# A change to a kernel

A Trainium2 kernel in raw Bass. Each change is traced through the code before it is run; then its result is given, and at the end why.

## The inputs

From the reference program:

~~~python
D_MODEL = 1024
BATCH = 1
SEQ = 2048
DEPTH = 1
D_MIX = D_MODEL
GROUP_W = D_MIX // 4
HEAD_DIM = 64
SC_WIDTH = GROUP_W
SC_KERNEL = 3
CF_WIDTH = GROUP_W
CF_KERNEL = 31
POOL_WIDTH = GROUP_W
POOL_WINDOWS = (2, 4, 8, 16)
POOL_GROUPS = len(POOL_WINDOWS)
POOL_GW = POOL_WIDTH // POOL_GROUPS
NSA_HEADS = GROUP_W // HEAD_DIM
NSA_KV_DIM = HEAD_DIM
CMP_BLOCK = 32
CMP_STRIDE = 16
CMP_HIDDEN = 256
SLC_BLOCK = 64
SLC_TOPN = 16
WIN = 512
Q_BLOCK = 128
ROPE_THETA = 10000.0
N_EXPERTS = 16
N_GROUPS = 4
EXPERTS_PER_GROUP = N_EXPERTS // N_GROUPS
TOPK_GROUP = 1
TOP_K = 2
D_EXPERT = 512
MOE_BLOCK = 256
DN_ALPHA = (2 * DEPTH) ** 0.25
DN_BETA = (8 * DEPTH) ** -0.25
LN_EPS = 1e-5
NEG = -1e30
FORCE = 1e4
IN_WIDTH = sum(IN_SIZES)
kernel_name = "hymba_style_conv_pool_nsa_moe_deepnorm"
~~~

The reference program's inputs, by name, type and shape:

~~~text
x: float32 [1, 2048, 1024]
w_in: float32 [1, 1024, 2188]
conv_a_w: float32 [1, 3, 256]
conv_b_w: float32 [1, 31, 256]
conv_b_b: float32 [1, 256]
cf_ln_g: float32 [1, 256]
cf_ln_b: float32 [1, 256]
pool_w: float32 [1, 4, 64, 64]
pool_scale: float32 [1, 256]
cmp_pe_k: float32 [1, 32, 64]
cmp_pe_v: float32 [1, 32, 64]
cmp_k_w1: float32 [1, 2048, 256]
cmp_k_w2: float32 [1, 256, 64]
cmp_v_w1: float32 [1, 2048, 256]
cmp_v_w2: float32 [1, 256, 64]
w_out: float32 [1, 1024, 1024]
ln1_g: float32 [1, 1024]
ln1_b: float32 [1, 1024]
ln2_g: float32 [1, 1024]
ln2_b: float32 [1, 1024]
router_w: float32 [1024, 16]
router_bias: float32 [16]
moe_w_gate: float32 [1, 16, 1024, 512]
moe_w_up: float32 [1, 16, 1024, 512]
moe_w_down: float32 [1, 16, 512, 1024]
~~~

## The kernel

This version passes the check below. Parts that the changes do not touch are left out, as marked.

~~~python
from contextlib import ExitStack
import numpy as np
import concourse.bass as bass
import concourse.mybir as mybir
F32 = mybir.dt.float32
BF16 = mybir.dt.bfloat16
F32R = mybir.dt.float32r
I32 = mybir.dt.int32
ACT = mybir.ActivationFunctionType
ALU = mybir.AluOpType
AX = mybir.AxisListType
P = 128
SEQ, D = 2048, 1024
KD = D // P
TC = 512
NCH = SEQ // TC
NT = SEQ // P
GW = 256
HD = 64
NH = 4
CK, AK = 31, 3
HB, HA, HC = CK - 1, AK - 1, 16
NCMP = (SEQ - 32) // 16 + 1
CHID = 256
NSEL = SEQ // 64
WT = 4
NE, DE = 16, 512
ALPHA = 2.0 ** 0.25
EPS = 1e-5
NEG = -1e30
FORCE = 1e4
USED = -3e38
NB = (2 * SEQ + NE * (P - 1)) // P + 1
NB += NB % 2
M_BG0, M_BV0, M_BG1, M_BV1, M_KC, M_KS, M_Q0, M_Q1, M_C0, M_C1 = range(10)
M_AC0, M_AH0, M_AB0, M_AC1, M_AH1, M_AB1 = range(10, 16)
NM = 16
NTM = 140
MJ = NM + 2
NBANK = 6
def column_tiles():
    r = lambda a, n=P: list(range(a, a + n))
    o_b, o_c, o_h, o_val, o_gate, o_p, o_q, o_kc = 0, 256, 512, 768, 1024, 1280, 1536, 1792
    vc, ks, vs, kw, vw, g = (o_kc + 64 * n for n in range(1, 7))
    tiles = [r(o_gate), r(o_val), r(o_gate + P), r(o_val + P), r(o_kc, 64) + r(vc, 64), r(ks, 64) + r(kw, 64),
             r(o_q), r(o_q + P), r(o_p), r(o_p + P),
             r(o_c), r(o_h), r(o_b), r(o_c + P), r(o_h + P), r(o_b + P)]
    return tiles, r(vs, 64) + r(vw, 64) + r(g, 12)
CH_A, CH_B, CH_BB, CH_G, CH_BE, CH_PS, CH_IW, CH_EPS = 0, 6, 68, 70, 72, 74, 76, 78
NCHAN = 79
C_PERM, C_MEAN, C_ID, C_ONE, C_TRIU = 0, P, 2 * P, 3 * P, 4 * P
C_VALID = 5 * P
C_KEEP = C_VALID + 4
C_ADD = C_KEEP + 64
C_EW = C_ADD + 64
C_GW = C_EW + 16
C_K128 = C_GW + 4
C_LT = C_K128 + 16
C_BIDX = C_LT + 256
C_TOK = C_BIDX + 64
C_PT = C_TOK + 16
NCONST = C_PT + 2 * NCH * 16
K_ID, K_TRI, K_WIN, K_CMP = 0, P, P + 512, P + 1024
NMASK = K_CMP + 256
def shape_constants():
# ... lines 66 to 110 left out
    ang = (np.arange(SEQ, dtype=np.float32)[None] * np.tile(inv, 4)[:, None]).astype(np.float32)
# ... lines 112 to 116 left out
    def rest(branch, i, k0, r, slot):
        g = 4 // r
        return [(branch, i, h, g, k0, r, slot, "tri") for h in range(0, NH, g)]
    def n_slc(i):
        return i // 4 + 1
# ... lines 122 to 135 left out
def hybrid_layer(nc, a, out):
# ... lines 137 to 142 left out
    x1_dram = nc.dram_tensor("x1_rows", (SEQ, D), F32).ap()
    y_dram = nc.dram_tensor("expert_rows", (NB * P, D), F32).ap()
    slot_dram = nc.dram_tensor("slot_token", ((NB + 1) * P, 1), I32).ap()
    with ExitStack() as ctx:
        sem_ = {}
        def sem(name):
            sem_[name] = ctx.enter_context(nc.semaphore(name))
            return sem_[name]
        ARENA = 55764
        ARENA_AT = -(-nc.sbuf_base // 32) * 32
        ctx.enter_context(nc.sbuf_tensor("arena", [P, ARENA], F32))
        top, carved = [0], []
        def carve(*shape, at=None, dtype=F32):
            n = int(np.prod(shape))
            if at is None:
                at = top[0]
                top[0] += -(-n // 8) * 8
            assert at + n <= ARENA, (at, n)
            v = nc.alloc_sbuf_tensor_at(f"at{at}_{len(carved)}", [P, n], dtype, offset=ARENA_AT + 4 * at)[:, :]
            carved.append(at)
            if len(shape) == 2:
                v = v.rearrange("p (a b) -> p a b", a=shape[0])
            if len(shape) == 3:
                v = v.rearrange("p (a b c) -> p a b c", a=shape[0], b=shape[1])
            return v
        def carve_parts(*shape, at=None):
            return carve(*shape, at=at, dtype=F32R)
        consts = carve(NCONST)
        chan = carve(NCHAN)
        masks = ctx.enter_context(nc.sbuf_tensor("masks", [P, NMASK], BF16))
        gates = carve(NT, 12)
        dest_w = carve(2, NT)
        dest_i = ctx.enter_context(nc.sbuf_tensor("dest_i", [P, 2, NT], I32))
        tok_i = ctx.enter_context(nc.sbuf_tensor("tok_i", [P, NT], I32))
        tables = ctx.enter_context(nc.sbuf_tensor("tables", [1, 3, 64], I32))
        PERSIST = top[0]
        yT = carve(KD, SEQ)
        QS = carve_parts(NH, SEQ)
        QR = carve(2, SEQ)
        AT_K = top[0]
        KS, KW = carve(SEQ), carve(SEQ)
        KSL, KWL = (carve_parts(SEQ, at=AT_K + n * SEQ) for n in range(2))
        VS = carve(NT, 65)
        VW = carve(NT, 65)
        TEMP = top[0]
        KC2 = yT[:, 6, :]
        VC2 = yT[:, 7, :]
        xT = [carve(KD, TC) for _ in range(2)]
        wt = [carve(KD, P) for _ in range(2)]
        w_tm = carve(KD, NTM)
        cs = carve(2, TC)
        stage = [carve(TC) for _ in range(4)]
        cpad = [carve(HC + TC) for _ in range(2)]
        bpad = [carve(HB + TC) for _ in range(2)]
        apad = [carve(HA + TC) for _ in range(2)]
        s_a, s_b = carve(HC + TC), carve(HC + TC)
        pd = [yT[:, 7, n * TC:(n + 1) * TC] for n in range(2)]
        pool_w = carve(2, P)
        t1, t2 = (yT[:, 7, n * TC:(n + 1) * TC] for n in (2, 3))
        sd = s_a[:, 0:TC]
        t2r = t2.bitcast(F32R)
        top[0] = TEMP
        w1 = [carve(16, CHID) for _ in range(2)]
        KSH, KWH = (carve_parts(SEQ, at=TEMP + n * SEQ) for n in range(2))
        w2 = carve(2, 2, P)
        pe2 = carve(2, 16)
        hT = [carve(2, P) for _ in range(2)]
        hbias = carve(4)
        kct = carve(2, P)
# ... lines 212 to 215 left out
        OB = [carve(NH, 7, 65) for _ in range(2)]
        nmx = [carve(NH, 8) for _ in range(2)]
        small = carve(16, 32)
        psm = carve(132)
        imp = [carve(NSEL) for _ in range(2)]
        yrow = [carve(GW) for _ in range(2)]
        qmask = carve(P)[0:NSEL, :].bitcast(BF16).rearrange("p (a b) -> p a b", a=2)
        top[0] = TEMP
        carve(KD // 2, D)
        w_outa = carve(KD // 2, D)
        w_outb = carve(KD // 2, D, at=PERSIST + KD * SEQ)
        xrow = [carve(D) for _ in range(2)]
        rrow = [carve(D) for _ in range(2)]
        x1row = [carve(D) for _ in range(2)]
        x1T = [carve(KD, P) for _ in range(2)]
        ln_g, ln_b = carve(D), carve(D)
        rw = carve(KD, NE)
        bst = [carve(16) for _ in range(2)]
        lgt = carve(NT, NE)
        aff = carve(NT, NE)
        top[0] = PERSIST
        rt = [carve(NT, NE) for _ in range(14)]
        r4 = [carve(NT, 4) for _ in range(8)]
        r1 = [carve(NT) for _ in range(8)]
        cnt16 = carve(4, NE)
        cmp256 = carve(NE, NE)
        tb = [carve(64, NE) for _ in range(3)]
        tb1 = [carve(64) for _ in range(3)]
        rbias = carve(NE)
        zero_i = ctx.enter_context(nc.sbuf_tensor("zero_i", [P, NB + 1], I32))
        top[0] = PERSIST
        WE = KD * DE * 2 + 4 * D
        wx = carve(2, WE)
        xg = [carve(D) for _ in range(2)]
        xgT = [carve(KD, P) for _ in range(2)]
        hrow = [carve(DE) for _ in range(2)]
        hTm = [carve(4, P) for _ in range(2)]
        yrw = [carve(D) for _ in range(2)]
        idx = [ctx.enter_context(nc.sbuf_tensor(f"idx{u}", [P, 1], I32)) for u in range(2)]
        ln2_g, ln2_b = carve(D), carve(D)
        top[0] = PERSIST
        ya = [carve(D) for _ in range(2)]
        yb = [carve(D) for _ in range(2)]
        xr = [carve(D) for _ in range(2)]
        fin = [carve(D) for _ in range(2)]
        b6 = [carve(16) for _ in range(2)]
        bank = [ctx.enter_context(nc.psum_tensor(f"bank{n}", [P, 512], F32)) for n in range(8)]
        C = lambda at, n: consts[:, at:at + n]
        ident = C(C_ID, P)
        for n in ("const_in", "chan_in", "mask_in", "mask_ready", "tm_in", "x_in", "w_in", "cs_in",
                  "tile_made", "tile_out", "zeroed", "stage_free", "cpad_free", "rope_made", "sp_made",
                  "free6", "free7", "conv_made", "pool_d", "cent", "squared", "std", "zed", "dve_step",
                  "w_in0", "w_in1", "x_in0", "x_in1", "xr_in0", "xr_in1", "g_in0", "g_in1", "ysto0", "ysto1", "idx0", "idx1",
                  "ya_in0", "ya_in1", "xr6_in0", "xr6_in1", "out60", "out61", "r6", "c6", "p6", "mk_in",
                  "yc_done", "yb_done", "p1_pe", "p1_act", "p1_dve",
                  "cw_in", "k_high", "k_low", "shifted", "ch_made", "ch_out", "cc_made", "cc_out",
                  "s_made", "max_made", "prob_made", "t_made", "pt_made", "o_made", "o_out", "pn_made",
                  "mk_made", "mkT_made", "mask_rows", "d_made", "f_made", "y_made", "yT_made", "yT_out",
                  "cd_step", "wo_in", "ln_in", "xr_in", "mix_made", "mix_used", "sq_in", "sq_out", "norm_made",
                  "x1_made", "x1_sto0", "x1_sto1", "xt_made", "xt_out", "lg_made", "lg_out",
                  "route_in", "aff_made", "oh_made", "cum_made", "dest_made", "zero_made", "slot_zero",
                  "slot_stored", "tab_made",
                  "we_in", "blk_seed", "idx_in", "g_in", "gx_made", "gx_out", "gu_made", "act_made", "h_made", "ht_made", "ht_out",
                  "dn_made", "dn_outa", "dn_outd", "y_stored", "blk_done",
                  "l2_in", "y6_in", "y6_r", "s6_in", "s6_out", "n6", "fin6", "stats6"):
            sem(n)
        S = sem_
        block = ctx.enter_context(nc.Block())
        @block.sync
        def _(sp):
            sp.dma_start(consts, a["consts"]).then_inc(S["const_in"], 16)
            sp.dma_start(yT[:, 6, 0:NMASK], a["masks"]).then_inc(S["mk_in"], 16)
            sp.dma_start(chan, a["chan"]).then_inc(S["chan_in"], 16)
            sp.dma_start(pool_w[:, :, :], a["pool_w"]).then_inc(S["chan_in"], 16)
            sp.dma_start(w_tm[:, :, :], a["w_tm"]).then_inc(S["tm_in"], 16)
            with sp.Fori(0, NCH // 2) as cc:
                for u in range(2):
                    c = cc * 2 + u
                    sp.wait_ge(S["tile_made"], MJ * c + 1)
                    sp.dma_start(xT[u][:, :, :], a["xT"][bass.ds(c, 1), :, :].rearrange("a p n -> (a p) n")
                                 ).then_inc(S[f"x_in{u}"], 16)
                    sp.wait_ge(S["rope_made"], 3 * c + 1)
                    sp.dma_start(cs[:, :, :], a["cs"][bass.ds(c, 1), :, :].rearrange("a p n -> (a p) n")
                                 ).then_inc(S["cs_in"], 16)
                    for m in range(NM):
                        before = MJ * c + m - 1 if m >= 2 else MJ * c + m - 3
                        sp.wait_ge(S["tile_made"], before + MJ + 1)
                        sp.dma_start(wt[m % 2][:, :, :], a["w_in"][m]).then_inc(S[f"w_in{m % 2}"], 16)
            sp.wait_ge(S["tile_made"], MJ * NCH + MJ + 1)
            sp.wait_ge(S["yb_done"], 2 * NCH)
            for n in range(2):
                sp.dma_start(w1[n][:, :, :], a["cmp_w1"][n]).then_inc(S["cw_in"], 16)
            sp.dma_start(w2[:, :, :, :], a["cmp_w2"]).then_inc(S["cw_in"], 16)
            sp.dma_start(pe2[:, :, :], a["cmp_pe"]).then_inc(S["cw_in"], 16)
            sp.wait_ge(S["ch_made"], 4)
            sp.dma_start(w_outa[:, :, :], a["w_out"][0]).then_inc(S["wo_in"], 16)
            sp.wait_ge(S["s_made"], len(units))
            sp.dma_start(w_outb[:, :, :], a["w_out"][1]).then_inc(S["wo_in"], 16)
            sp.wait_ge(S["yT_out"], NT)
            sp.dma_start(ln_g, a["ln1_g"][None, :].to_broadcast((P, D))).then_inc(S["ln_in"], 16)
            sp.dma_start(ln_b, a["ln1_b"][None, :].to_broadcast((P, D))).then_inc(S["ln_in"], 16)
            sp.dma_start(rw[:, :, :], a["router_w"]).then_inc(S["ln_in"], 16)
            for t in range(NT):
                if t >= 2:
                    sp.wait_ge(S["mix_used"], 2 * (t - 1))
                sp.dma_start(xrow[t % 2], a["x"][t * P:(t + 1) * P, :]).then_inc(S[f"xr_in{t % 2}"], 16)
            sp.wait_ge(S["zero_made"], 1)
            sp.dma_start(slot_dram.rearrange("(p n) o -> p (n o)", p=P), zero_i[:, :]).then_inc(S["slot_zero"], 16)
            sp.wait_ge(S["lg_out"], NT)
            sp.dma_start(rbias, a["router_bias"][None, :].to_broadcast((P, NE))).then_inc(S["route_in"], 16)
            sp.wait_ge(S["tab_made"], 1)
            sp.dma_start(ln2_g, a["ln2_g"][None, :].to_broadcast((P, D))).then_inc(S["l2_in"], 16)
            sp.dma_start(ln2_b, a["ln2_b"][None, :].to_broadcast((P, D))).then_inc(S["l2_in"], 16)
            for e in range(NE):
                if e >= 1:
                    sp.wait_ge(S["we_in"], 48 * e)
                if e >= 2:
                    done = sp.value_load(tables[0:1, 1, e - 2:e - 1], min_val=0, max_val=NB)
                    sp.wait_ge(S["blk_done"], done + 1)
                for n in range(3):
                    sp.dma_start(wx[:, e % 2, n * KD * DE:(n + 1) * KD * DE], a["w_exp"][e, n]
                                 ).then_inc(S["we_in"], 16)
            with sp.Fori(0, NT // 2) as tt:
                for u in range(2):
                    t = tt * 2 + u
                    sp.wait_ge(S["r6"], t + 1)
                    sp.dma_start(xr[u], x1_dram[bass.ds(t * P, P), :]).then_inc(S[f"xr6_in{u}"], 16)
            sp.wait_ge(S["out60"], 8 * NT + 16)
            sp.wait_ge(S["out61"], 8 * NT + 16)
        @block.tensor
        def _(pe):
            pe.sem_inc(S["tile_made"], MJ + 1)
            pe.wait_ge(S["const_in"], 16)
            pe.wait_ge(S["chan_in"], 32)
            pe.wait_ge(S["tm_in"], 16)
            def special(b, free, value, out_, lhs_rhs):
                pe.wait_ge(S[free], value)
                for n, (l, r) in enumerate(lhs_rhs):
                    mm = pe.matmul(out_, l, r, start=(n == 0), stop=(n == len(lhs_rhs) - 1))
                mm.then_inc(S["sp_made"], 1)
            with pe.Fori(0, NCH // 2) as cc:
                for u in range(2):
                    c = cc * 2 + u
                    cols = bass.ds(c * TC, TC)
                    for j in range(MJ):
                        if j == 0:
                            pe.wait_ge(S[f"x_in{u}"], 16 * cc + 16)
                        pe.wait_ge(S["tile_out"], MJ * c + j + 1)
                        ps = bank[j % NBANK]
                        if j < NM:
# ... lines 366 to 369 left out
                        else:
                            for s in range(2):
                                tok = (j - NM) * 2 + s
                                for k in range(KD):
                                    mm = pe.matmul(ps[:, s * NTM:(s + 1) * NTM], xT[u][:, k, tok * P:(tok + 1) * P],
                                                   w_tm[:, k, :], start=(k == 0), stop=(k == KD - 1))
                        mm.then_inc(S["tile_made"], 1)
                        if j == M_C0:
                            pe.wait_ge(S["tile_out"], MJ * c + NBANK + M_KS + 1)
                            special(6, "free6", 4 * c + 1, bank[6][:], [(C(C_PERM, P), stage[0])])
                        if j == M_C1:
                            pe.wait_ge(S["tile_out"], MJ * c + NBANK + M_Q0 + 1)
                            special(7, "free7", 3 * c + 1, bank[7][:], [(C(C_PERM, P), QR[:, 0, cols])])
                        if j == M_AC0:
                            pe.wait_ge(S["tile_out"], MJ * c + NBANK + M_Q1 + 1)
                            special(6, "free6", 4 * c + 2, bank[6][:], [(C(C_PERM, P), QR[:, 1, cols])])
                        if j == M_AH0:
# ... lines 387 to 496 left out
            def turn_mask(i):
                pe.wait_ge(S["mk_made"], i - 7)
                pe.wait_ge(S["yT_out"], rows[0])
                pe.transpose(bank[7][0:NSEL, 0:P], imp[0], ident).then_inc(S["mkT_made"], 1)
                turned[0] += 1
            def turn_rows(i):
                pe.wait_ge(S["y_made"], i + 1)
                if turned[0]:
                    pe.wait_ge(S["mask_rows"], turned[0])
                if i:
                    pe.wait_ge(S["yT_out"], i)
                rows[0] += 1
                for m in range(2):
                    mm = pe.transpose(bank[7][:, 256 + m * P:256 + (m + 1) * P], yrow[i % 2][:, m * P:(m + 1) * P], ident)
                mm.then_inc(S["yT_made"], 1)
            N = len(units)
# ... lines 513 to 527 left out
            def mix(t):
                if t >= 2:
                    pe.wait_ge(S["mix_used"], 2 * (t - 1))
                for m in range(2):
                    for k in range(KD):
                        mm = pe.matmul(bank[2 * (t % 2) + m][:], yT[:, k, t * P:(t + 1) * P],
                                       (w_outa, w_outb)[k // 4][:, k % 4, m * 512:(m + 1) * 512], start=(k == 0), stop=(k == KD - 1))
                mm.then_inc(S["mix_made"], 1)
            def turn_x1(t):
                pe.wait_ge(S["x1_made"], t + 1)
                if t >= 1:
                    pe.wait_ge(S["xt_out"], 2 * t)
                for k in range(KD):
                    mm = pe.transpose(bank[4 + k // 4][:, (k % 4) * P:(k % 4 + 1) * P], x1row[t % 2][:, k * P:(k + 1) * P], ident)
                mm.then_inc(S["xt_made"], 1)
            def logits(t):
                pe.wait_ge(S["xt_out"], 2 * (t + 1))
                if t >= 1:
                    pe.wait_ge(S["lg_out"], t)
                for k in range(KD):
                    mm = pe.matmul(bank[6][:, 0:NE], x1T[t % 2][:, k, :], rw[:, k, :], start=(k == 0), stop=(k == KD - 1))
                mm.then_inc(S["lg_made"], 1)
            for t in range(NT + 2):
                if t < NT:
# ... lines 552 to 554 left out
                if t >= 2:
                    logits(t - 2)
            pe.wait_ge(S["oh_made"], 1)
            oh = rt[0][:, :, :].rearrange("p a b -> p (a b)")
            pe.matmul(bank[0][:, 0:256], C(C_TRIU, P), oh, start=True, stop=True)
            pe.matmul(bank[1][:, 0:256], C(C_ONE, P), oh, start=True, stop=True).then_inc(S["cum_made"], 1)
            pe.wait_ge(S["tab_made"], 1)
            def turn_in(b, u, half_b=0):
                pe.wait_ge(S[f"g_in{u}"], 16 * (b // 2 if isinstance(b, int) else half_b) + 16)
                pe.wait_ge(S["gx_out"], 2 * b + 1)
                for k in range(KD):
                    mm = pe.transpose(bank[k // 4][:, (k % 4) * P:(k % 4 + 1) * P], xg[u][:, k * P:(k + 1) * P], ident)
                mm.then_inc(S["gx_made"], 1)
            pe.sem_inc(S["blk_done"], 1)
            pe.sem_inc(S["ht_made"], 2)
            turn_in(0, 0)
            with pe.Fori(0, NB // 2) as bb:
                for u in range(2):
                    b = bb * 2 + u
                    e = pe.value_load(tables[0:1, 0, bass.ds(b, 1)], min_val=0, max_val=NE - 1)
                    half = pe.value_load(tables[0:1, 2, bass.ds(b, 1)], min_val=0, max_val=1)
                    pe.wait_ge(S["we_in"], e * 48 + 48)
                    pe.wait_ge(S["gx_out"], 2 * b + 3)
                    pe.wait_ge(S["h_made"], b + 1)
# ... lines 579 to 603 left out
        def _(act):
# ... lines 605 to 607 left out
            def apart():
                act.wait_ge(S["zeroed"], 1)
            with act.Fori(0, NCH // 2) as cc:
                for u in range(2):
# ... lines 612 to 615 left out
                    def copy_out(j):
                        ps = bank[j % NBANK]
                        if j not in slot:
                            apart()
                        act.wait_ge(S["tile_made"], MJ * c + MJ + 1 + j + 1)
                        if j in slot:
                            s, v = slot[j]
# ... lines 623 to 716 left out
            N = len(units)
# ... lines 718 to 734 left out
            for t in range(NT + 1):
# ... lines 736 to 739 left out
                if t >= 1:
                    q = t - 1
                    act.wait_ge(S["xt_made"], q + 1)
                    if q >= 2:
                        act.wait_ge(S["lg_made"], q - 1)
                    for m in range(2):
                        act.activation(x1T[q % 2][:, 4 * m:4 * m + 4, :].rearrange("p a b -> p (a b)"), bank[4 + m][:],
                                       ACT.Copy).then_inc(S["xt_out"], 1)
                if t >= 2:
                    q = t - 2
                    act.wait_ge(S["lg_made"], q + 1)
                    act.activation(lgt[:, q, :], bank[6][:, 0:NE], ACT.Copy).then_inc(S["lg_out"], 1)
            act.wait_ge(S["lg_made"], NT)
            act.activation(lgt[:, NT - 1, :], bank[6][:, 0:NE], ACT.Copy).then_inc(S["lg_out"], 1)
            act.wait_ge(S["lg_out"], NT)
            act.activation(aff[:, :, :], lgt[:, :, :], ACT.Sigmoid).then_inc(S["aff_made"], 1)
            act.sem_inc(S["gx_out"], 1)
            act.sem_inc(S["dn_outa"], 1)
            act.sem_inc(S["ysto0"], 16)
            act.sem_inc(S["ysto1"], 16)
            act.wait_ge(S["tab_made"], 1)
            def copy_in(b, u):
                act.wait_ge(S["gx_made"], b + 1)
                for m in range(2):
                    act.activation(xgT[u][:, 4 * m:4 * m + 4, :].rearrange("p a b -> p (a b)"), bank[m][:],
                                   ACT.Copy).then_inc(S["gx_out"], 1)
            copy_in(0, 0)
            with act.Fori(0, NB // 2) as bb:
                for u in range(2):
                    b = bb * 2 + u
                    act.wait_ge(S["gu_made"], b + 1)
                    act.wait_ge(S["ht_made"], b + 1)
                    act.activation(hrow[u], bank[2][:], ACT.Silu).then_inc(S["act_made"], 1)
                    copy_in(b + 1, 1 - u)
                    act.wait_ge(S["blk_done"], b + 2)
                    act.wait_ge(S[f"ysto{u}"], 16 * bb + 16)
                    act.activation(yrw[u][:, 0:512], bank[5][:], ACT.Copy).then_inc(S["dn_outa"], 1)
                    act.wait_ge(S["dn_outa"], b + 2)
                    act.wait_ge(S["dn_outd"], b + 2)
                    act.dma_start(y_dram[bass.ds(b * P, P), :], yrw[u]).then_inc(S[f"ysto{u}"], 16)
            act.sem_inc(S["out60"], 16)
            act.sem_inc(S["out61"], 16)
            with act.Fori(0, NT // 2) as tt:
                for u in range(2):
# ... lines 784 to 787 left out
                    act.wait_ge(S["p6"], t + 1)
                    act.dma_start(out[bass.ds(t * P, P), :], fin[u]).then_inc(S[f"out6{u}"], 16)
        @block.vector
        def _(ve):
            V_STEPS = [0]
            def step(ins):
                V_STEPS[0] += 1
                ins.then_inc(S["dve_step"], 1)
                return V_STEPS[0]
# ... lines 797 to 817 left out
            PER = 88
            with ve.Fori(0, NCH // 2) as cc:
                for u in range(2):
# ... lines 821 to 823 left out
                    def need(n):
                        ve.wait_ge(S["dve_step"], PER * c + n)
                    at = [0, 0]
                    for n in range(2):
                        ve.wait_ge(S["tile_out"], MJ * c + NBANK + 2 * n + 2)
                        ve.tensor_tensor(bpad[n][:, HB:HB + TC], stage[2 * n], stage[2 * n + 1], ALU.mult
                                         ).then_inc(S["stage_free"], 1)
# ... lines 831 to 841 left out
                            if k < CK - 1:
                                at[n] = step(ins)
                            else:
                                ins.then_inc(S["conv_made"], 1)
                    for n in range(2):
                        step(ve.tensor_copy(bpad[n][:, 0:HB], bpad[n][:, TC:TC + HB]))
                    ve.wait_ge(S["cs_in"], 16 * c + 16)
                    srcs = [(stage[0], bank[6], "free6"), (QR[:, 0, cols], bank[7], "free7"),
                            (QR[:, 1, cols], bank[6], "free6")]
                    for n, (src, ps, free) in enumerate(srcs):
                        ve.wait_ge(S["sp_made"], 7 * c + n + 1)
                        if n:
                            ve.wait_ge(S["rope_made"], 3 * c + n + 1)
# ... lines 855 to 877 left out
                    for n in range(2):
                        x = cpad[n]
                        ve.wait_ge(S["tile_out"], MJ * c + NBANK + M_C0 + n + 1)
                        E = HC + TC
                        q = step(ve.tensor_tensor(s_a[:, 1:E], x[:, 1:E], x[:, 0:E - 1], ALU.add))
# ... lines 883 to 933 left out
            BASE = PER * NCH
            V_STEPS[0] = 0
            def need(n):
                ve.wait_ge(S["dve_step"], BASE + n)
# ... lines 938 to 950 left out
            def maxes(n):
                un = units[n]
                ve.wait_ge(S["s_made"], n + 1)
                ps = bank[n % 3]
                if un[0] == "cmp":
                    ins = ve.tensor_reduce(nmx[un[1] % 2][:, :, 7:8],
                                           ps[:].rearrange("p (h n) -> p h n", h=NH)[:, :, 0:NCMP], AX.X, ALU.max, negate=True)
                else:
                    br, i, h0, g, k0, t, slot, mask = un
                    ins = ve.tensor_reduce(nmx[i % 2][:, h0:h0 + g, slot:slot + 1],
                                           ps[:, 0:g * t * P].rearrange("p (g n) -> p g n", g=g), AX.X, ALU.max, negate=True)
                ins.then_inc(S["max_made"], 1)
# ... lines 963 to 976 left out
            def copy_turned(n):
                un = units[n]
                ve.wait_ge(S["t_made"], n + 1)
                if n >= 3:
                    ve.wait_ge(S["o_made"], n - 2)
                ps = bank[3 + n % 2]
                if un[0] == "cmp":
                    ins = ve.tensor_copy(probT[n % 3][0:NCMP, :], ps[0:NCMP, :])
                else:
                    w_ = un[3] * un[5] * P
                    ins = ve.tensor_copy(probT[n % 3][:, 0:w_], ps[:, 0:w_])
                ins.then_inc(S["pt_made"], 1)
# ... lines 989 to 1014 left out
            def rows_of_mask(i):
                ve.wait_ge(S["mkT_made"], i - 7)
                ve.tensor_copy(qmask[:, i % 2, :], bank[7][0:NSEL, 0:P]).then_inc(S["mask_rows"], 1)
            MM = small[:, 0:4, 0:2]
            LL, RR = small[:, 4:8, 0:2], small[:, 4:8, 2:4]
            def shifts(i):
                ns, nw = n_slc[i], n_win[i]
                q = step(ve.tensor_reduce(MM[:, :, 0:1], nmx[i % 2][:, :, 0:ns], AX.X, ALU.min))
                q = step(ve.tensor_reduce(MM[:, :, 1:2], nmx[i % 2][:, :, ns:ns + nw], AX.X, ALU.min))
                need(q)
                for m, (lo, k) in enumerate(((0, ns), (ns, nw))):
                    ins = ve.tensor_tensor(small[:, 0:4, 8 + lo:8 + lo + k], MM[:, :, m:m + 1].to_broadcast((P, NH, k)),
                                           nmx[i % 2][:, :, lo:lo + k], ALU.subtract)
                    if m == 0:
                        continue
                    ins.then_inc(S["d_made"], 1)
            def combine(i):
# ... lines 1032 to 1055 left out
                ve.tensor_reduce(yrow[i % 2].rearrange("p (h d o) -> p h d o", h=NH, o=1),
                                 v.rearrange("p h n d -> p h d n"), AX.X, ALU.add).then_inc(S["y_made"], 1)
            N = len(units)
            for n in range(-1, N + 5):
# ... lines 1060 to 1076 left out
            for t in range(NT):
                u = t % 2
                r_, st = rrow[u], bst[u]
                ve.wait_ge(S["mix_made"], t + 1)
                ve.wait_ge(S[f"xr_in{u}"], 16 * (t // 2) + 16)
                for m in range(2):
# ... lines 1083 to 1087 left out
                q = step(ve.bn_stats(st[:, 6:12], r_[:, 512:1024]))
                need(q)
                ve.bn_aggr(st[:, 12:14], st[:, 0:12]).then_inc(S["sq_in"], 1)
                ve.wait_ge(S["sq_out"], t + 1)
                q = step(ve.reciprocal(st[:, 15:16], st[:, 14:15]))
                need(q)
                if t >= 2:
                    ve.wait_ge(S["xt_made"], t - 1)
                    ve.wait_ge(S[f"x1_sto{u}"], 16 * (t // 2))
                ve.tensor_scalar(x1row[u], r_, st[:, 12:13], st[:, 15:16], ALU.subtract, ALU.mult
                                 ).then_inc(S["norm_made"], 1)
            ve.wait_ge(S["aff_made"], 1)
            ve.wait_ge(S["route_in"], 16)
            def do(ins):
                need(step(ins))
            b16 = lambda x, n: x[:, :, None].to_broadcast((P, NT, n))
# ... lines 1104 to 1116 left out
            def first_max(out_, x, order, eq, wgt, m1, m2, n):
                do(ve.tensor_reduce(m1[:, :, None], x, AX.X, ALU.max))
                do(ve.tensor_tensor(eq, x, b16(m1, n), ALU.is_equal))
                do(ve.tensor_tensor(wgt, eq, order[:, None, :].to_broadcast((P, NT, n)), ALU.mult))
                do(ve.tensor_reduce(m2[:, :, None], wgt, AX.X, ALU.max))
                do(ve.tensor_tensor(out_, wgt, b16(m2, n), ALU.is_equal))
# ... lines 1123 to 1128 left out
            for c in range(2):
# ... lines 1130 to 1133 left out
                do(ve.tensor_reduce(r1[4 + c][:, :, None], rt[6][:, :, :], AX.X, ALU.add))
            ve.tensor_tensor(rt[0][:, :, :], rt[8][:, :, :], rt[9][:, :, :], ALU.add).then_inc(S["oh_made"], 1)
            do(ve.tensor_tensor(r1[2], r1[4], r1[5], ALU.add))
            do(ve.reciprocal(r1[3], r1[2]))
            for c in range(2):
                do(ve.tensor_tensor(dest_w[:, c, :], r1[4 + c], r1[3], ALU.mult))
            ve.wait_ge(S["cum_made"], 1)
            fl = lambda t: t[:, :, :].rearrange("p a b -> p (a b)")
            do(ve.tensor_copy(fl(rt[10]), bank[0][:, 0:256]))
# ... lines 1143 to 1162 left out
            ve.sem_inc(S["dest_made"], 1)
            do(ve.tensor_tensor(tb[0][0:1, :, :], incl[0:1, None, :].to_broadcast((1, 64, NE)),
                                consts[0:1, C_BIDX:C_BIDX + 64, None].to_broadcast((1, 64, NE)), ALU.is_le))
            do(ve.tensor_reduce(tb1[0][0:1, :, None], tb[0][0:1, :, :], AX.X, ALU.add))
            do(ve.tensor_scalar(tb1[0][0:1, :], tb1[0][0:1, :], float(NE - 1), None, ALU.min))
            do(ve.tensor_copy(tables[0:1, 0, :], tb1[0][0:1, :]))
            do(ve.tensor_copy(tables[0:1, 1, 0:NE], incl[0:1, :]))
            do(ve.tensor_scalar(tables[0:1, 2, :], tables[0:1, 0, :], 1, None, ALU.bitwise_and))
            ve.sem_inc(S["tab_made"], 1)
            ve.sem_inc(S["h_made"], 1)
            ve.sem_inc(S["ht_out"], 1)
            ve.sem_inc(S["dn_outd"], 1)
            with ve.Fori(0, NB // 2) as bb:
                for u in range(2):
                    b = bb * 2 + u
                    ve.wait_ge(S["act_made"], b + 1)
                    ve.tensor_tensor(hrow[u], hrow[u], bank[3][:], ALU.mult).then_inc(S["h_made"], 1)
                    ve.wait_ge(S["ht_made"], b + 3)
                    ve.tensor_copy(hTm[u][:, :, :].rearrange("p a b -> p (a b)"), bank[4][:]).then_inc(S["ht_out"], 1)
                    ve.wait_ge(S["blk_done"], b + 2)
                    ve.wait_ge(S[f"ysto{u}"], 16 * bb + 16)
                    ve.tensor_copy(yrw[u][:, 512:1024], bank[6][:]).then_inc(S["dn_outd"], 1)
            ve.sem_inc(S["r6"], 2)
            ve.sem_inc(S["c6"], 2)
            base6 = BASE + V_STEPS[0]
            with ve.Fori(0, NT // 2) as tt:
                for u in range(2):
                    t = tt * 2 + u
                    V_STEPS[0] = 6 * u
                    def need6(n):
                        ve.wait_ge(S["dve_step"], base6 + 12 * tt + n)
                    st = b6[u]
                    ve.wait_ge(S[f"ya_in{u}"], 32 * tt + 32)
                    q = step(ve.tensor_scalar(ya[u], ya[u], dest_w[:, 0, bass.ds(t, 1)], None, ALU.mult))
                    need6(q)
                    q = step(ve.scalar_tensor_tensor(ya[u], yb[u], dest_w[:, 1, bass.ds(t, 1)], ya[u], ALU.mult, ALU.add))
                    need6(q)
                    ve.wait_ge(S[f"xr6_in{u}"], 16 * tt + 16)
                    ve.scalar_tensor_tensor(ya[u], xr[u], ALPHA, ya[u], ALU.mult, ALU.add).then_inc(S["r6"], 1)
                    ve.wait_ge(S["r6"], t + 3)
                    step(ve.bn_stats(st[:, 0:6], ya[u][:, 0:512]))
                    q = step(ve.bn_stats(st[:, 6:12], ya[u][:, 512:1024]))
                    need6(q)
                    ve.sem_inc(S["stats6"], 1)
                    q = step(ve.bn_aggr(st[:, 12:14], st[:, 0:12]))
# ... lines 1208 to 1211 left out
                    need6(q)
                    ve.wait_ge(S[f"out6{u}"], 16 * tt + 16)
                    ve.tensor_scalar(fin[u], ya[u], st[:, 12:13], st[:, 15:16], ALU.subtract, ALU.mult
                                     ).then_inc(S["c6"], 1)
        @block.gpsimd
        def _(po):
            po.memset(zero_i[:, :], 0).then_inc(S["zero_made"], 1)
            po.wait_ge(S["ln_in"], 48)
            for t in range(NT):
                x_ = x1row[t % 2]
                po.wait_ge(S["norm_made"], t + 1)
                po.tensor_tensor(x_, x_, ln_g, ALU.mult).then_inc(S["n6"], 1)
                po.wait_ge(S["n6"], t + 1)
                po.tensor_tensor(x_, x_, ln_b, ALU.add).then_inc(S["x1_made"], 1)
                po.wait_ge(S["x1_made"], t + 1)
                po.dma_start(x1_dram[t * P:(t + 1) * P, :], x_).then_inc(S[f"x1_sto{t % 2}"], 16)
            po.wait_ge(S["slot_zero"], 16)
            po.wait_ge(S["dest_made"], 1)
            for c in range(2):
                for t in range(NT):
                    po.indirect_dma_start(slot_dram, bass.IndirectOffsetOnAxis(ap=dest_i[:, c, t:t + 1], axis=0),
                                          tok_i[:, t:t + 1], None).then_inc(S["slot_stored"], 16)
            po.wait_ge(S["slot_stored"], 32 * NT)
            po.wait_ge(S["x1_sto0"], 8 * NT)
            po.wait_ge(S["x1_sto1"], 8 * NT)
            po.wait_ge(S["tab_made"], 1)
            def fetch(b, u, n, wait_free):
                if wait_free:
                    po.wait_ge(S["gx_made"], b - 1)
                po.dma_start(idx[u][:, :], slot_dram[bass.ds(b * P, P), :]).then_inc(S[f"idx{u}"], 16)
                po.wait_ge(S[f"idx{u}"], 16 * n + 16)
                po.sem_inc(S["idx_in"], 1)
                po.indirect_dma_start(xg[u], None, x1_dram, bass.IndirectOffsetOnAxis(ap=idx[u][:, 0:1], axis=0)
                                      ).then_inc(S[f"g_in{u}"], 16)
            fetch(0, 0, 0, False)
            fetch(1, 1, 0, False)
            fetch(2, 0, 1, True)
            with po.Fori(0, NB // 2 - 1) as bb:
                for u in range(2):
                    fetch(bb * 2 + u + 3, 1 - u, bb + 1 + u, True)
            po.wait_ge(S["ysto0"], 16 + 8 * NB)
            po.wait_ge(S["ysto1"], 16 + 8 * NB)
            po.wait_ge(S["l2_in"], 32)
            po.wait_ge(S["gx_made"], NB + 1)
            def rows(t, u):
                for c, buf in enumerate((ya, yb)):
                    po.indirect_dma_start(buf[u], None, y_dram,
                                          bass.IndirectOffsetOnAxis(ap=dest_i[:, c, t:t + 1], axis=0)
                                          ).then_inc(S[f"ya_in{u}"], 16)
            rows(0, 0)
            rows(1, 1)
            for t in range(NT):
                u = t % 2
                po.wait_ge(S["c6"], t + 3)
                po.tensor_tensor(fin[u], fin[u], ln2_g, ALU.mult).then_inc(S["fin6"], 1)
                po.wait_ge(S["fin6"], t + 1)
                po.tensor_tensor(fin[u], fin[u], ln2_b, ALU.add).then_inc(S["p6"], 1)
                if t + 2 < NT:
                    rows(t + 2, u)
# ... lines 1271 to 1310 left out
def kernel(**inputs):
    import concourse.bacc as bacc
    from concourse.bass_utils import run_bass_kernel_spmd
    arrays = layout(**inputs)
    nc = bacc.Bacc("TRN2", target_bir_lowering=False, num_devices=1, dynamic_dma_scratch_size=2048)
    aps = {n[3:]: nc.dram_tensor(n, v.shape, F32, kind="ExternalInput").ap() for n, v in arrays.items()}
    out = nc.dram_tensor("out", (SEQ, D), F32, kind="ExternalOutput").ap()
    hybrid_layer(nc, aps, out)
    r = run_bass_kernel_spmd(nc, [arrays], core_ids=[0])
    return r.results[0]["out"].reshape(1, SEQ, D)
~~~

## The check

Each version is built for the chip and then run in the instruction-level simulator with its race detector on. The run must end, and the outputs must be finite and agree with the reference within bounds. A version can fail by a data race, a semaphore race, a deadlock, NaN or inf, wrong values, a read of memory that it has not written, or a refusal by the build. The simulator fills memory that was never written with NaN and refuses most reads of bytes that still belong to an earlier tile.

## Change 1, to the kernel above

~~~diff
--- before.py
+++ after.py
@@ -176,6 +176,7 @@
         tok_i = ctx.enter_context(nc.sbuf_tensor("tok_i", [P, NT], I32))
         tables = ctx.enter_context(nc.sbuf_tensor("tables", [1, 3, 64], I32))
         PERSIST = top[0]
+        WE = KD * DE * 2 + 4 * D
         yT = carve(KD, SEQ)
         QS = carve_parts(NH, SEQ)
         QR = carve(2, SEQ)
@@ -202,7 +203,7 @@
         sd = s_a[:, 0:TC]
         t2r = t2.bitcast(F32R)
         top[0] = TEMP
-        w1 = [carve(16, CHID) for _ in range(2)]
+        w1 = [carve(16, CHID), carve(16, CHID, at=ARENA - 16 * CHID)]
         KSH, KWH = (carve_parts(SEQ, at=TEMP + n * SEQ) for n in range(2))
         w2 = carve(2, 2, P)
         pe2 = carve(2, 16)
@@ -220,19 +221,20 @@
         imp = [carve(NSEL) for _ in range(2)]
         yrow = [carve(GW) for _ in range(2)]
         qmask = carve(P)[0:NSEL, :].bitcast(BF16).rearrange("p (a b) -> p a b", a=2)
-        top[0] = TEMP
-        carve(KD // 2, D)
-        w_outa = carve(KD // 2, D)
         w_outb = carve(KD // 2, D, at=PERSIST + KD * SEQ)
-        xrow = [carve(D) for _ in range(2)]
-        rrow = [carve(D) for _ in range(2)]
-        x1row = [carve(D) for _ in range(2)]
+        xrow = [carve(D, at=PERSIST + KD * SEQ + (4 + n) * D) for n in range(2)]
+        rrow = [carve(D, at=PERSIST + KD * SEQ + (6 + n) * D) for n in range(2)]
+        w_outa = carve(KD // 2, D, at=ARENA - KD // 2 * D)
+        top[0] = PERSIST + 2 * WE
+        x1s = carve(NT, D)
+        AFTER_X1 = top[0]
         x1T = [carve(KD, P) for _ in range(2)]
         ln_g, ln_b = carve(D), carve(D)
         rw = carve(KD, NE)
         bst = [carve(16) for _ in range(2)]
         lgt = carve(NT, NE)
         aff = carve(NT, NE)
+        assert top[0] <= ARENA - KD // 2 * D
         top[0] = PERSIST
         rt = [carve(NT, NE) for _ in range(14)]
         r4 = [carve(NT, 4) for _ in range(8)]
@@ -244,8 +246,8 @@
         rbias = carve(NE)
         zero_i = ctx.enter_context(nc.sbuf_tensor("zero_i", [P, NB + 1], I32))
         top[0] = PERSIST
-        WE = KD * DE * 2 + 4 * D
         wx = carve(2, WE)
+        top[0] = AFTER_X1
         xg = [carve(D) for _ in range(2)]
         xgT = [carve(KD, P) for _ in range(2)]
         hrow = [carve(DE) for _ in range(2)]
@@ -256,7 +258,6 @@
         top[0] = PERSIST
         ya = [carve(D) for _ in range(2)]
         yb = [carve(D) for _ in range(2)]
-        xr = [carve(D) for _ in range(2)]
         fin = [carve(D) for _ in range(2)]
         b6 = [carve(16) for _ in range(2)]
         bank = [ctx.enter_context(nc.psum_tensor(f"bank{n}", [P, 512], F32)) for n in range(8)]
@@ -272,7 +273,7 @@
                   "s_made", "max_made", "prob_made", "t_made", "pt_made", "o_made", "o_out", "pn_made",
                   "mk_made", "mkT_made", "mask_rows", "d_made", "f_made", "y_made", "yT_made", "yT_out",
                   "cd_step", "wo_in", "ln_in", "xr_in", "mix_made", "mix_used", "sq_in", "sq_out", "norm_made",
-                  "x1_made", "x1_sto0", "x1_sto1", "xt_made", "xt_out", "lg_made", "lg_out",
+                  "x1_made", "x1_stored", "xt_made", "xt_out", "lg_made", "lg_out",
                   "route_in", "aff_made", "oh_made", "cum_made", "dest_made", "zero_made", "slot_zero",
                   "slot_stored", "tab_made",
                   "we_in", "blk_seed", "idx_in", "g_in", "gx_made", "gx_out", "gu_made", "act_made", "h_made", "ht_made", "ht_out",
@@ -321,25 +322,22 @@
                 sp.dma_start(xrow[t % 2], a["x"][t * P:(t + 1) * P, :]).then_inc(S[f"xr_in{t % 2}"], 16)
             sp.wait_ge(S["zero_made"], 1)
             sp.dma_start(slot_dram.rearrange("(p n) o -> p (n o)", p=P), zero_i[:, :]).then_inc(S["slot_zero"], 16)
-            sp.wait_ge(S["lg_out"], NT)
+            sp.wait_ge(S["mix_made"], NT)
             sp.dma_start(rbias, a["router_bias"][None, :].to_broadcast((P, NE))).then_inc(S["route_in"], 16)
+            sp.wait_ge(S["norm_made"], NT)
+            for n in range(3):
+                sp.dma_start(wx[:, 1, n * KD * DE:(n + 1) * KD * DE], a["w_exp"][0, n]).then_inc(S["we_in"], 16)
             sp.wait_ge(S["tab_made"], 1)
             sp.dma_start(ln2_g, a["ln2_g"][None, :].to_broadcast((P, D))).then_inc(S["l2_in"], 16)
             sp.dma_start(ln2_b, a["ln2_b"][None, :].to_broadcast((P, D))).then_inc(S["l2_in"], 16)
-            for e in range(NE):
-                if e >= 1:
-                    sp.wait_ge(S["we_in"], 48 * e)
+            for e in range(1, NE):
+                sp.wait_ge(S["we_in"], 48 * e)
                 if e >= 2:
                     done = sp.value_load(tables[0:1, 1, e - 2:e - 1], min_val=0, max_val=NB)
                     sp.wait_ge(S["blk_done"], done + 1)
                 for n in range(3):
-                    sp.dma_start(wx[:, e % 2, n * KD * DE:(n + 1) * KD * DE], a["w_exp"][e, n]
+                    sp.dma_start(wx[:, 1 - e % 2, n * KD * DE:(n + 1) * KD * DE], a["w_exp"][e, n]
                                  ).then_inc(S["we_in"], 16)
-            with sp.Fori(0, NT // 2) as tt:
-                for u in range(2):
-                    t = tt * 2 + u
-                    sp.wait_ge(S["r6"], t + 1)
-                    sp.dma_start(xr[u], x1_dram[bass.ds(t * P, P), :]).then_inc(S[f"xr6_in{u}"], 16)
             sp.wait_ge(S["out60"], 8 * NT + 16)
             sp.wait_ge(S["out61"], 8 * NT + 16)
         @block.tensor
@@ -538,7 +536,7 @@
                 if t >= 1:
                     pe.wait_ge(S["xt_out"], 2 * t)
                 for k in range(KD):
-                    mm = pe.transpose(bank[4 + k // 4][:, (k % 4) * P:(k % 4 + 1) * P], x1row[t % 2][:, k * P:(k + 1) * P], ident)
+                    mm = pe.transpose(bank[4 + k // 4][:, (k % 4) * P:(k % 4 + 1) * P], x1s[:, t, k * P:(k + 1) * P], ident)
                 mm.then_inc(S["xt_made"], 1)
             def logits(t):
                 pe.wait_ge(S["xt_out"], 2 * (t + 1))
@@ -568,7 +566,8 @@
             pe.sem_inc(S["blk_done"], 1)
             pe.sem_inc(S["ht_made"], 2)
             turn_in(0, 0)
-            with pe.Fori(0, NB // 2) as bb:
+            pairs = pe.value_load(tables[0:1, 1, NE:NE + 1], min_val=1, max_val=NB // 2)
+            with pe.Fori(0, NB // 2) as bb, pe.If_lt(bb, pairs):
                 for u in range(2):
                     b = bb * 2 + u
                     e = pe.value_load(tables[0:1, 0, bass.ds(b, 1)], min_val=0, max_val=NE - 1)
@@ -764,7 +763,8 @@
                     act.activation(xgT[u][:, 4 * m:4 * m + 4, :].rearrange("p a b -> p (a b)"), bank[m][:],
                                    ACT.Copy).then_inc(S["gx_out"], 1)
             copy_in(0, 0)
-            with act.Fori(0, NB // 2) as bb:
+            pairs = act.value_load(tables[0:1, 1, NE:NE + 1], min_val=1, max_val=NB // 2)
+            with act.Fori(0, NB // 2) as bb, act.If_lt(bb, pairs):
                 for u in range(2):
                     b = bb * 2 + u
                     act.wait_ge(S["gu_made"], b + 1)
@@ -1091,10 +1091,7 @@
                 ve.wait_ge(S["sq_out"], t + 1)
                 q = step(ve.reciprocal(st[:, 15:16], st[:, 14:15]))
                 need(q)
-                if t >= 2:
-                    ve.wait_ge(S["xt_made"], t - 1)
-                    ve.wait_ge(S[f"x1_sto{u}"], 16 * (t // 2))
-                ve.tensor_scalar(x1row[u], r_, st[:, 12:13], st[:, 15:16], ALU.subtract, ALU.mult
+                ve.tensor_scalar(x1s[:, t, :], r_, st[:, 12:13], st[:, 15:16], ALU.subtract, ALU.mult
                                  ).then_inc(S["norm_made"], 1)
             ve.wait_ge(S["aff_made"], 1)
             ve.wait_ge(S["route_in"], 16)
@@ -1167,12 +1164,16 @@
             do(ve.tensor_scalar(tb1[0][0:1, :], tb1[0][0:1, :], float(NE - 1), None, ALU.min))
             do(ve.tensor_copy(tables[0:1, 0, :], tb1[0][0:1, :]))
             do(ve.tensor_copy(tables[0:1, 1, 0:NE], incl[0:1, :]))
-            do(ve.tensor_scalar(tables[0:1, 2, :], tables[0:1, 0, :], 1, None, ALU.bitwise_and))
+            do(ve.tensor_scalar(tables[0:1, 2, :], tables[0:1, 0, :], 1, 1, ALU.bitwise_and, ALU.bitwise_xor))
+            do(ve.tensor_scalar(tb1[1][0:1, :], consts[0:1, C_BIDX:C_BIDX + 64], 2.0, incl[0:1, NE - 1:NE], ALU.mult, ALU.is_lt))
+            do(ve.tensor_reduce(tb1[2][0:1, 0:1], tb1[1][0:1, :], AX.X, ALU.add))
+            do(ve.tensor_copy(tables[0:1, 1, NE:NE + 1], tb1[2][0:1, 0:1]))
             ve.sem_inc(S["tab_made"], 1)
             ve.sem_inc(S["h_made"], 1)
             ve.sem_inc(S["ht_out"], 1)
             ve.sem_inc(S["dn_outd"], 1)
-            with ve.Fori(0, NB // 2) as bb:
+            pairs = ve.value_load(tables[0:1, 1, NE:NE + 1], min_val=1, max_val=NB // 2)
+            with ve.Fori(0, NB // 2) as bb, ve.If_lt(bb, pairs):
                 for u in range(2):
                     b = bb * 2 + u
                     ve.wait_ge(S["act_made"], b + 1)
@@ -1197,8 +1198,8 @@
                     need6(q)
                     q = step(ve.scalar_tensor_tensor(ya[u], yb[u], dest_w[:, 1, bass.ds(t, 1)], ya[u], ALU.mult, ALU.add))
                     need6(q)
-                    ve.wait_ge(S[f"xr6_in{u}"], 16 * tt + 16)
-                    ve.scalar_tensor_tensor(ya[u], xr[u], ALPHA, ya[u], ALU.mult, ALU.add).then_inc(S["r6"], 1)
+                    ve.scalar_tensor_tensor(ya[u], x1s[:, bass.ds(t, 1), :].rearrange("p a n -> p (a n)"), ALPHA, ya[u],
+                                            ALU.mult, ALU.add).then_inc(S["r6"], 1)
                     ve.wait_ge(S["r6"], t + 3)
                     step(ve.bn_stats(st[:, 0:6], ya[u][:, 0:512]))
                     q = step(ve.bn_stats(st[:, 6:12], ya[u][:, 512:1024]))
@@ -1218,13 +1219,13 @@
             po.memset(zero_i[:, :], 0).then_inc(S["zero_made"], 1)
             po.wait_ge(S["ln_in"], 48)
             for t in range(NT):
-                x_ = x1row[t % 2]
+                x_ = x1s[:, t, :]
                 po.wait_ge(S["norm_made"], t + 1)
                 po.tensor_tensor(x_, x_, ln_g, ALU.mult).then_inc(S["n6"], 1)
                 po.wait_ge(S["n6"], t + 1)
                 po.tensor_tensor(x_, x_, ln_b, ALU.add).then_inc(S["x1_made"], 1)
                 po.wait_ge(S["x1_made"], t + 1)
-                po.dma_start(x1_dram[t * P:(t + 1) * P, :], x_).then_inc(S[f"x1_sto{t % 2}"], 16)
+                po.dma_start(x1_dram[t * P:(t + 1) * P, :], x_).then_inc(S["x1_stored"], 16)
             po.wait_ge(S["slot_zero"], 16)
             po.wait_ge(S["dest_made"], 1)
             for c in range(2):
@@ -1232,8 +1233,7 @@
                     po.indirect_dma_start(slot_dram, bass.IndirectOffsetOnAxis(ap=dest_i[:, c, t:t + 1], axis=0),
                                           tok_i[:, t:t + 1], None).then_inc(S["slot_stored"], 16)
             po.wait_ge(S["slot_stored"], 32 * NT)
-            po.wait_ge(S["x1_sto0"], 8 * NT)
-            po.wait_ge(S["x1_sto1"], 8 * NT)
+            po.wait_ge(S["x1_stored"], 16 * NT)
             po.wait_ge(S["tab_made"], 1)
             def fetch(b, u, n, wait_free):
                 if wait_free:
@@ -1246,13 +1246,14 @@
             fetch(0, 0, 0, False)
             fetch(1, 1, 0, False)
             fetch(2, 0, 1, True)
-            with po.Fori(0, NB // 2 - 1) as bb:
+            pairs = po.value_load(tables[0:1, 1, NE:NE + 1], min_val=1, max_val=NB // 2)
+            with po.Fori(0, NB // 2 - 1) as bb, po.If_lt(bb + 1, pairs):
                 for u in range(2):
                     fetch(bb * 2 + u + 3, 1 - u, bb + 1 + u, True)
-            po.wait_ge(S["ysto0"], 16 + 8 * NB)
-            po.wait_ge(S["ysto1"], 16 + 8 * NB)
+            po.wait_ge(S["ysto0"], pairs * 16 + 16)
+            po.wait_ge(S["ysto1"], pairs * 16 + 16)
             po.wait_ge(S["l2_in"], 32)
-            po.wait_ge(S["gx_made"], NB + 1)
+            po.wait_ge(S["gx_made"], pairs * 2 + 1)
             def rows(t, u):
                 for c, buf in enumerate((ya, yb)):
                     po.indirect_dma_start(buf[u], None, y_dram,
~~~

### Trace

1. Diff in order. `WE` = 12288 moves up. `w1[1]` moves to ARENA-4096. `xrow`, `rrow` go into the QS region and `w_outa` to ARENA-4096. `x1s` [16 x 1024] replaces `x1row`. MoE buffers start at `AFTER_X1`; `xr` goes. `x1_stored` replaces `x1_sto0/1`. sync: the `rbias` wait becomes `mix_made`, expert 0 loads early into half 1, parity flips, and the `xr` loop goes. PE, act, ve and po loops gain `If_lt(bb, pairs)`. ve loses the `xt_made` and `x1_sto` waits, flips table row 2, computes `pairs` and reads `x1s` at the end. po end waits use `pairs`.

2. Addresses in words. NCONST = 1272, so PERSIST = 1272+80+192+32 = 1576. yT ends at 17960, QS 26152, QR 30248, K 34344, VS/VW 36424 = TEMP. `x1s` = 1576+24576 = 26152 to 42536. Then x1T 44584, ln 46632, rw 46760, bst 46792, lgt 47048, aff 47304; the assert limit is 51668. MoE: xg 44584, xgT 46632, hrow 47656, hTm 48680, yrw 50728, ln2 52776, under 55764. The space fits.

3. Attention scratch against `w_outa` (51668 to 55764). Scratch formerly began after two `w1` tiles; it now begins 4096 lower. The old end was at most 55764 by carve's assert, so the new end is at most 51668 for anything carved from `top`. Lines 212 to 215 are left out; an explicit `at=` there cannot be seen. `w_outa` covers exactly `w1[1]` and loads after `ch_made` 4, as it did over the old `w1[1]`.

4. Does loading `w1[1]` early overwrite phase-one data? Phase-one layout: xT to 44616, wt 46664, w_tm 47784, cs 48808, stage 50856, cpad 51912, bpad 53000, apad 54040, s_a/s_b 55096, pool_w 55352. The old `w1` covered xT only. The new `w1[1]` covers the end of cpad[1], bpad, apad, s_a, s_b and pool_w. The sync waits are `tile_made` MJ*NCH+MJ+1 and `yb_done` 2*NCH. The first ends every tile matmul. The second ends whatever increments `yb_done`, in lines left out. If that output follows the last use of s_a (`sd` aliases it), apad and pool_w, the load is ordered; a later short-convolution step would race. The printed lines neither close nor prove this, so it stays a risk.

5. xrow 22056 to 24104 and rrow 24104 to 26152 lie in QS beside w_outb 17960 to 22056. QS is read by score matmuls; sync has passed `s_made` len(units) before `w_outb`, and `yT_out` NT before xrow. rrow is written after `mix_made`. Ordered.

6. `x1s` over QR, K, V and low scratch: ve writes row tile 0 only after `mix_made` 1; all score and value matmuls precede it. The removed waits guarded a two-buffer rotation; `x1s[:, t, :]` is fresh for each t, so t = 0, 2 and 15 never reuse a slot. bst is still paired through `sq_in`/`sq_out`.

7. Early `rbias`: words 9384 to 9400, in yT. Its last readers are the mix matmuls, closed by `sp.wait_ge(S["mix_made"], NT)`. Routing scratch ends at 9400.

8. Early expert 0: `wx[:, 1]` is 13864 to 26152, above routing scratch. It covers yT's end, w_outb, xrow and rrow. `mix_made` NT closes the first two; `norm_made` NT, on the op that reads rrow last, closes the rest. Expert 1 goes to half 0 after `tab_made`, which follows a waited `do`. Table row 2 = (e and 1) xor 1: e=0 gives 1, e=1 gives 0, matching `1 - e % 2`. Expert 2 into half 1 waits `blk_done` incl[0]+1, counting expert 0's blocks plus the seed.

9. `pairs`: values 2*b < incl[15] are summed, giving ceil(total/2). Block indices come from C_BIDX, already compared with `incl`. Total is 32 to 47, so pairs is 16 to 24, inside the bounds. The operands of the new `is_lt` instruction are fp32 SBUF on partition 0, with an immediate and a [1,1] pointer scalar; the Trainium skill's VectorE page allows both kinds. `tables[0:1,1,16]` is written before `tab_made`, and all four engines load it after that. Row 1 has 64 columns.

10. Counts with pairs = n. PE: `gx_made` = 1+2n and `blk_done` = 1+2n. po fetches 0, 1, 2, then 3..2n while bb+1 < n: 2n+1 gathers, matching 2n+1 turns. With n = 16 the last trip is bb = 14, fetching 31 and 32. The last fetch waits `gx_made` 2n-1, reachable. `ysto` = 16+16n each. sync's largest wait is incl[13]+1, at most 2n+1. No deadlock; n = 24 gives the old constants 400 and 49.

11. Skipped padding blocks: do they drop a needed wait? NB = 48 exceeds the largest total 47, so block 47 always used expert 15 and PE always waited `we_in` 768 before the final phase wrote `ya` over half 0. Now that wait occurs when expert 15 owns tokens or total is odd. With 4096 assignments over 16 experts an empty expert 15 is improbable; then its load into words 1576 to 13864 would be unordered with `ya`. Remote for these inputs. Skipped blocks' y rows are never gathered, since dest_i points only into real blocks.

12. MoE buffers over old ones: xg over x1T, xgT over ln_g/ln_b, hrow over rw, bst, lgt and aff, ln2 over w_outa. Each is written after `tab_made`, which follows `aff_made`, hence all logits, transposes and po's `x1_made`. Closed through that chain.

13. `x1_stored` is shared by 16 DMAs in flight. The Trainium skill's DMA page warns that partial values of a shared semaphore say nothing; the only wait is for the full 16*NT = 256, so nothing partial is used.

14. Final phase: ya, yb, fin reach 7720. `x1s` is untouched by MoE buffers (below 26152 or above 42536), and po's writes are ordered before ve by the chain of step 12. `scalar_tensor_tensor` has two SBUF inputs starting at partition 0. Sync's `r6` wait disappears with its loop; ve still waits `r6` t+3 = 2 seeds plus t+1. Act lines 784 to 787 are left out; the diff leaves them untouched.

15. Weighing: counts, parity, addresses and lifetimes agree. The riskiest new access is the `w1[1]` load over apad, s_a and pool_w, resting on `sp.wait_ge(S["yb_done"], 2 * NCH)`, whose producer is unseen. The next risk is the lost `we_in` 768 wait. No failure is shown, so a pass is forecast, with a data race the likeliest alternative.

Verdict before the run: it passes the check (chance of passing: 66 in 100).

### Result

The version was refused by the build.

~~~text
AssertionError: SBUF tensor at51668_33_82 offset=208848 not aligned to 32
  line 1319, in kernel: hybrid_layer(nc, aps, out)
  line 206, in hybrid_layer: w1 = [carve(16, CHID), carve(16, CHID, at=ARENA - 16 * CHID)]
  line 161, in carve: v = nc.alloc_sbuf_tensor_at(f"at{at}_{len(carved)}", [P, n], dtype, offset=ARENA_AT + 4 * at)[:, :]
~~~

## Trying a fix

The message says that `alloc_sbuf_tensor_at` refuses byte offset 208848, for the tensor carved at word 51668, as no multiple of 32. `carve` computes `ARENA_AT + 4 * at`: 4 * 51668 = 206672, so `ARENA_AT` is 2176, which is aligned. Word 51668 is 8 * 6458 + 4. It comes from `ARENA - 16 * CHID` in the change's new `w1` line, and `w_outa` repeats the slip. Both starts must be multiples of 8 words; `ARENA` = 55760 mends both at once.

A second build fault lies behind it. `If_lt` takes register handles, but the change gives it runtime values: `pairs` comes from `value_load`, and `bb` from `Fori`. The four guards need a condition built from those values, so that skipping padding blocks survives; `If(bb < pairs)` supplies it.

~~~diff
--- before.py
+++ after.py
@@ -149,5 +149,5 @@
             sem_[name] = ctx.enter_context(nc.semaphore(name))
             return sem_[name]
-        ARENA = 55764
+        ARENA = 55760
         ARENA_AT = -(-nc.sbuf_base // 32) * 32
         ctx.enter_context(nc.sbuf_tensor("arena", [P, ARENA], F32))
@@ -568,5 +568,5 @@
             turn_in(0, 0)
             pairs = pe.value_load(tables[0:1, 1, NE:NE + 1], min_val=1, max_val=NB // 2)
-            with pe.Fori(0, NB // 2) as bb, pe.If_lt(bb, pairs):
+            with pe.Fori(0, NB // 2) as bb, pe.If(bb < pairs):
                 for u in range(2):
                     b = bb * 2 + u
@@ -765,5 +765,5 @@
             copy_in(0, 0)
             pairs = act.value_load(tables[0:1, 1, NE:NE + 1], min_val=1, max_val=NB // 2)
-            with act.Fori(0, NB // 2) as bb, act.If_lt(bb, pairs):
+            with act.Fori(0, NB // 2) as bb, act.If(bb < pairs):
                 for u in range(2):
                     b = bb * 2 + u
@@ -1174,5 +1174,5 @@
             ve.sem_inc(S["dn_outd"], 1)
             pairs = ve.value_load(tables[0:1, 1, NE:NE + 1], min_val=1, max_val=NB // 2)
-            with ve.Fori(0, NB // 2) as bb, ve.If_lt(bb, pairs):
+            with ve.Fori(0, NB // 2) as bb, ve.If(bb < pairs):
                 for u in range(2):
                     b = bb * 2 + u
@@ -1248,5 +1248,5 @@
             fetch(2, 0, 1, True)
             pairs = po.value_load(tables[0:1, 1, NE:NE + 1], min_val=1, max_val=NB // 2)
-            with po.Fori(0, NB // 2 - 1) as bb, po.If_lt(bb + 1, pairs):
+            with po.Fori(0, NB // 2 - 1) as bb, po.If(bb + 1 < pairs):
                 for u in range(2):
                     fetch(bb * 2 + u + 3, 1 - u, bb + 1 + u, True)
~~~

Both tail tiles now start at word 51664, byte offset 208832 = 32 * 6526. Phase one ends at 55352, so four words fewer should fit. The guards compare the same values, so trip counts and semaphore totals stay as traced. The risks are the spelling of the condition, which no printed line uses, and the early `w1[1]` load over apad, s_a and pool_w behind `yb_done`, whose producer is left out. A pass is somewhat more likely than not. Chance of passing: 55 in 100.

The patched version passed the check.

The run confirms that the five patched lines together build and pass, race detector on; it was not run on a chip. The patch cures the fault and keeps the skipping of padding blocks. The arena loses four words. No printed message bears on `If_lt`, so the second build fault is not shown, and no run tested the four `If` hunks alone. One place to mend remains: `rows(0, 0)` still has no wait of its own for `we_in` at 768.

## Why change 1 failed

The rule that decides the case is that the offset given to `alloc_sbuf_tensor_at`, as `carve` calls it here, must be a multiple of 32 bytes. It comes from the message. The code hints at it twice: `ARENA_AT` is rounded to 32 bytes, and `top[0] += -(-n // 8) * 8` steps in 8 words. Before the change the odd size was harmless in the printed lines: there `ARENA` only sizes the arena tensor and bounds the assert, and carves start at `top` or at multiples of 8.

On a chip. The build refuses this version, so no program exists and nothing reaches a chip.

The trace in hindsight. Step 2 closed with "The space fits" after comparing ends, and used 51668 as a limit without dividing it by 8. Steps 3 and 4 then placed `w_outa` and `w1[1]` there and asked only about overlap and order. It was assumed that any word address inside the arena is legal for `at=`. Step 15's finding that the addresses agree rests on the same assumption and is false.

Step 1 gives the gpsimd loop the guard `If_lt(bb, pairs)`, but the diff has `po.If_lt(bb + 1, pairs)`, which is what step 10 counts with. The run of the patched version reported no race at the load of step 4. The case of step 11, an empty expert 15 with an even block total, is still unguarded in the patched version; a pass on these inputs does not rule it out for others.

To carry over. When a change places a buffer at an explicit address, such as one counted back from the arena's end, divide the resulting byte offset by the allocator's alignment, which the rounding in the carving helper suggests. Checking that the buffer fits and overlaps nothing live is not enough.
